# Decode attention over the paged cache: two slots for keys, query and selector, with the next sample's key transposes, key copy and fill issued ahead

A Trainium2 kernel in raw Bass, reviewed for correctness before it was run.

## The reference

~~~python
import math
import jax, jax.numpy as jnp
from jax import lax
import numpy as np
D_MODEL = 1024
BATCH = 1
SEQ = 1024
DEPTH = 2
DEC_BATCH = 8
DEC_SEQ = 1
PAST_LEN = 1024
PAGE_SIZE = 128
S5_WIDTH = D_MODEL // 2
S5_GROUP = 16
S5_GROUPS = S5_WIDTH // S5_GROUP
S5_STATE = 64
MLSTM_WIDTH = D_MODEL - S5_WIDTH
MLSTM_HEAD_DIM = 128
MLSTM_HEADS = MLSTM_WIDTH // MLSTM_HEAD_DIM
MLSTM_CHUNK = 64
ATT_HEAD_DIM = 128
ATT_HEADS = D_MODEL // ATT_HEAD_DIM
ATT_KV_HEADS = 2
ATT_GROUP = ATT_HEADS // ATT_KV_HEADS
ATT_WIDTH = ATT_HEADS * ATT_HEAD_DIM
IDX_HEADS = 8
IDX_DIM = 64
TOPK_MAX = 256
Q_BLOCK = 128
D_FF = 4 * D_MODEL
EPS = 1e-6
IN0_SIZES = (S5_WIDTH, MLSTM_WIDTH, MLSTM_WIDTH, MLSTM_WIDTH, MLSTM_WIDTH, MLSTM_HEADS, MLSTM_HEADS)
IN1_SIZES = (ATT_WIDTH, ATT_KV_HEADS * ATT_HEAD_DIM, ATT_KV_HEADS * ATT_HEAD_DIM, IDX_HEADS * IDX_DIM, IDX_DIM, IDX_HEADS)
IN0_WIDTH = sum(IN0_SIZES)
IN1_WIDTH = sum(IN1_SIZES)
kernel_name = "hybrid_s5_mlstm_dsa_decoder_step"
def split_cols(z, sizes):
    out, start = [], 0
    for s in sizes:
        out.append(z[..., start:start + s])
        start += s
    return out
def rms_norm(x, g):
    xf = x.astype(jnp.float32)
    y = xf * lax.rsqrt(jnp.mean(xf * xf, axis=-1, keepdims=True) + EPS)
    return (y * g.astype(jnp.float32)).astype(x.dtype)
def sq_relu_mlp(x, w_up, w_down):
    h = jax.nn.relu(x @ w_up)
    return (h * h) @ w_down
def s5_scan(u, h_re, h_im, lam_re, lam_im, log_dt, b_re, b_im, c_re, c_im, d_skip, w_glu, b_glu):
    f32 = jnp.float32
    bsz, t, _ = u.shape
    uf = u.astype(f32)
    lam = lax.complex(lam_re.astype(f32), lam_im.astype(f32))
    dt = jnp.exp(log_dt.astype(f32))[:, None]
    lam_bar = jnp.exp(lam * dt)
    b_bar = ((lam_bar - 1.0) / lam)[..., None] * lax.complex(b_re.astype(f32), b_im.astype(f32))
    ug = uf.reshape(bsz, t, S5_GROUPS, S5_GROUP).astype(jnp.complex64)
    bu = jnp.einsum('gpc,btgc->btgp', b_bar, ug)
    h0 = lax.complex(h_re.astype(f32), h_im.astype(f32))
    bu = bu.at[:, 0].add(lam_bar * h0)
    a = jnp.broadcast_to(lam_bar, bu.shape)
    def combine(l, r):
        a_l, b_l = l
        a_r, b_r = r
        return a_l * a_r, a_r * b_l + b_r
    _, hs = lax.associative_scan(combine, (a, bu), axis=1)
    c = lax.complex(c_re.astype(f32), c_im.astype(f32))
    y = jnp.einsum('gcp,btgp->btgc', c, hs).real.reshape(bsz, t, S5_WIDTH) + d_skip.astype(f32) * uf
    y = jax.nn.gelu(y)
    y = y * jax.nn.sigmoid(y @ w_glu.astype(f32) + b_glu.astype(f32))
    h_last = hs[:, -1]
    return y.astype(u.dtype), jnp.real(h_last).astype(h_re.dtype), jnp.imag(h_last).astype(h_im.dtype)
def mlstm_chunkwise(q, k, v, i_pre, f_pre, c0, n0, m0):
    f32 = jnp.float32
    bsz, t, nh, dh = q.shape
    ch = MLSTM_CHUNK if t % MLSTM_CHUNK == 0 else t
    nc = t // ch
    def to_chunks(z):
        z = z.astype(f32).reshape((bsz, nc, ch) + z.shape[2:])
        return jnp.swapaxes(jnp.moveaxis(z, 1, 0), 2, 3)
    qc, kc, vc = to_chunks(q), to_chunks(k) * (dh ** -0.5), to_chunks(v)
    ic = to_chunks(i_pre)
    lfc = jax.nn.log_sigmoid(to_chunks(f_pre))
    causal = jnp.tril(jnp.ones((ch, ch), dtype=bool))
    def step(carry, inp):
        c, n, m = carry
        qj, kj, vj, ij, lfj = inp
        b = jnp.cumsum(lfj, axis=-1)
        dmat = jnp.where(causal, b[..., :, None] - b[..., None, :] + ij[..., None, :], -jnp.inf)
        a = b + m[..., None]
        mj = jnp.maximum(a, jnp.max(dmat, axis=-1))
        w_intra = jnp.exp(dmat - mj[..., None])
        w_inter = jnp.exp(a - mj)
        s = jnp.einsum('bhtd,bhsd->bhts', qj, kj) * w_intra
        num = jnp.einsum('bhts,bhsd->bhtd', s, vj) + w_inter[..., None] * jnp.einsum('bhtk,bhkv->bhtv', qj, c)
        den = jnp.sum(s, axis=-1) + w_inter * jnp.einsum('bhtk,bhk->bht', qj, n)
        h = num / jnp.maximum(jnp.abs(den), jnp.exp(-mj))[..., None]
        m_new = mj[..., -1]
        w_end = jnp.exp(b[..., -1:] - b + ij - m_new[..., None])
        decay = jnp.exp(b[..., -1] + m - m_new)
        c_new = decay[..., None, None] * c + jnp.einsum('bhs,bhsk,bhsv->bhkv', w_end, kj, vj)
        n_new = decay[..., None] * n + jnp.einsum('bhs,bhsk->bhk', w_end, kj)
        return (c_new, n_new, m_new), h
    (c_f, n_f, m_f), hs = lax.scan(step, (c0.astype(f32), n0.astype(f32), m0.astype(f32)), (qc, kc, vc, ic, lfc))
    hs = jnp.swapaxes(jnp.moveaxis(hs, 0, 1), 2, 3).reshape(bsz, t, nh, dh)
    return hs, c_f.astype(c0.dtype), n_f.astype(n0.dtype), m_f.astype(m0.dtype)
def s5_mlstm_mixer(xn, h_re, h_im, c0, n0, m0, w_in, lam_re, lam_im, log_dt, b_re, b_im, c_re, c_im,
                   d_skip, w_glu, b_glu, b_igate, b_fgate, w_out):
    bsz, t, _ = xn.shape
    u, q, k, v, o, ig, fg = split_cols(xn @ w_in, IN0_SIZES)
    y_s5, h_re_new, h_im_new = s5_scan(u, h_re, h_im, lam_re, lam_im, log_dt, b_re, b_im, c_re, c_im,
                                       d_skip, w_glu, b_glu)
    heads = lambda z: z.reshape(bsz, t, MLSTM_HEADS, MLSTM_HEAD_DIM)
    h, c_new, n_new, m_new = mlstm_chunkwise(heads(q), heads(k), heads(v), ig + b_igate, fg + b_fgate, c0, n0, m0)
    y_ml = (jax.nn.sigmoid(o.astype(jnp.float32)) * h.reshape(bsz, t, MLSTM_WIDTH)).astype(xn.dtype)
    y = jnp.concatenate([y_s5, y_ml], axis=-1) @ w_out
    return y, (h_re_new, h_im_new, c_new, n_new, m_new)
def dsa_project(xn, w_in):
    bsz, t, _ = xn.shape
    q, k, v, qi, ki, wi = split_cols(xn @ w_in, IN1_SIZES)
    q = q.reshape(bsz, t, ATT_HEADS, ATT_HEAD_DIM)
    k = k.reshape(bsz, t, ATT_KV_HEADS, ATT_HEAD_DIM)
    v = v.reshape(bsz, t, ATT_KV_HEADS, ATT_HEAD_DIM)
    qi = qi.reshape(bsz, t, IDX_HEADS, IDX_DIM)
    return q, k, v, qi, ki, wi
def dsa_block(q, qi, wi, qpos, ki_all, gather_kv):
    f32 = jnp.float32
    bsz, nq = q.shape[0], q.shape[1]
    s_len = ki_all.shape[1]
    topk = min(TOPK_MAX, s_len // 4)
    logits = jnp.einsum('bqhd,bsd->bqhs', qi.astype(f32), ki_all.astype(f32)) * (IDX_DIM ** -0.5)
    score = jnp.einsum('bqhs,bqh->bqs', jax.nn.relu(logits), wi.astype(f32) * (IDX_HEADS ** -0.5))
    visible = jnp.arange(s_len)[None, :] <= qpos[:, None]
    score = jnp.where(visible[None], score, -jnp.inf)
    _, idx = lax.top_k(score, topk)
    valid = idx <= qpos[None, :, None]
    k_sel, v_sel = gather_kv(idx)
    qg = q.reshape(bsz, nq, ATT_KV_HEADS, ATT_GROUP, ATT_HEAD_DIM).astype(f32)
    att = jnp.einsum('bqgrd,bqkgd->bqgrk', qg, k_sel.astype(f32)) * (ATT_HEAD_DIM ** -0.5)
    att = jnp.where(valid[:, :, None, None, :], att, -jnp.inf)
    p = jax.nn.softmax(att, axis=-1)
    o = jnp.einsum('bqgrk,bqkgd->bqgrd', p, v_sel.astype(f32))
    return o.reshape(bsz, nq, ATT_WIDTH).astype(q.dtype)
def dsa_attend(q, qi, wi, qpos, ki_all, gather_kv, w_out):
    bsz, t = q.shape[0], q.shape[1]
    fn = lambda qb, qib, wib, pb: dsa_block(qb, qib, wib, pb, ki_all, gather_kv)
    if t % Q_BLOCK != 0 or t <= Q_BLOCK:
        out = fn(q, qi, wi, qpos)
    else:
        nb = t // Q_BLOCK
        split = lambda z: jnp.moveaxis(z.reshape((bsz, nb, Q_BLOCK) + z.shape[2:]), 1, 0)
        out = lax.map(lambda a: fn(*a), (split(q), split(qi), split(wi), qpos.reshape(nb, Q_BLOCK)))
        out = jnp.moveaxis(out, 0, 1).reshape(bsz, t, ATT_WIDTH)
    return out @ w_out
def gather_rows(rows, idx):
    return jax.vmap(lambda r, i: r[i])(rows, idx)
def gather_paged(pool, page_table, new_rows, idx):
    past_len = page_table.shape[1] * PAGE_SIZE
    in_past = idx < past_len
    pidx = jnp.minimum(idx, past_len - 1)
    phys = jax.vmap(lambda pt, i: pt[i])(page_table, pidx // PAGE_SIZE)
    from_past = pool[phys, pidx % PAGE_SIZE]
    from_new = gather_rows(new_rows, jnp.clip(idx - past_len, 0, new_rows.shape[1] - 1))
    mask = in_past.reshape(in_past.shape + (1,) * (from_past.ndim - in_past.ndim))
    return jnp.where(mask, from_past, from_new.astype(from_past.dtype))
def setup_inputs(seed: int = 0) -> dict:
    key = jax.random.key(seed)
    ks = iter(jax.random.split(key, 48))
    f32 = jnp.float32
    nrm = lambda shape, scale: jax.random.normal(next(ks), shape, f32) * scale
    n_pages = PAST_LEN // PAGE_SIZE
    n_used = DEC_BATCH * n_pages
    n_phys = n_used + max(1, n_used // 4)
    page_table = jax.random.permutation(next(ks), n_phys)[:n_used].reshape(DEC_BATCH, n_pages).astype(jnp.int32)
    return {
        "x_prompt": nrm((BATCH, SEQ, D_MODEL), 1.0),
        "x_sample": nrm((DEC_BATCH, DEC_SEQ, D_MODEL), 1.0),
        "state_s5_re": nrm((DEC_BATCH, S5_GROUPS, S5_STATE), 0.1),
        "state_s5_im": nrm((DEC_BATCH, S5_GROUPS, S5_STATE), 0.1),
        "state_mlstm_c": nrm((DEC_BATCH, MLSTM_HEADS, MLSTM_HEAD_DIM, MLSTM_HEAD_DIM), MLSTM_HEAD_DIM ** -0.5),
        "state_mlstm_n": nrm((DEC_BATCH, MLSTM_HEADS, MLSTM_HEAD_DIM), MLSTM_HEAD_DIM ** -0.5),
        "state_mlstm_m": nrm((DEC_BATCH, MLSTM_HEADS), 0.5),
        "cache_k": nrm((n_phys, PAGE_SIZE, ATT_KV_HEADS, ATT_HEAD_DIM), 1.0),
        "cache_v": nrm((n_phys, PAGE_SIZE, ATT_KV_HEADS, ATT_HEAD_DIM), 1.0),
        "cache_kidx": nrm((n_phys, PAGE_SIZE, IDX_DIM), 1.0),
        "page_table": page_table,
        "norm_mix": 1.0 + nrm((DEPTH, D_MODEL), 0.01),
        "norm_mlp": 1.0 + nrm((DEPTH, D_MODEL), 0.01),
        "norm_final": 1.0 + nrm((D_MODEL,), 0.01),
        "w_in0": nrm((D_MODEL, IN0_WIDTH), D_MODEL ** -0.5),
        "s5_lam_re": -0.5 + nrm((S5_GROUPS, S5_STATE), 0.01),
        "s5_lam_im": math.pi * jnp.arange(S5_STATE, dtype=f32)[None, :] + nrm((S5_GROUPS, S5_STATE), 0.01),
        "s5_log_dt": jax.random.uniform(next(ks), (S5_GROUPS,), f32, math.log(1e-3), math.log(1e-1)),
        "s5_b_re": nrm((S5_GROUPS, S5_STATE, S5_GROUP), (2 * S5_GROUP) ** -0.5),
        "s5_b_im": nrm((S5_GROUPS, S5_STATE, S5_GROUP), (2 * S5_GROUP) ** -0.5),
        "s5_c_re": nrm((S5_GROUPS, S5_GROUP, S5_STATE), (2 * S5_STATE) ** -0.5),
        "s5_c_im": nrm((S5_GROUPS, S5_GROUP, S5_STATE), (2 * S5_STATE) ** -0.5),
        "s5_d": nrm((S5_WIDTH,), 1.0),
        "w_glu": nrm((S5_WIDTH, S5_WIDTH), S5_WIDTH ** -0.5),
        "b_glu": nrm((S5_WIDTH,), 0.01),
        "b_igate": nrm((MLSTM_HEADS,), 0.1),
        "b_fgate": jnp.linspace(3.0, 6.0, MLSTM_HEADS, dtype=f32) + nrm((MLSTM_HEADS,), 0.01),
        "w_out0": nrm((S5_WIDTH + MLSTM_WIDTH, D_MODEL), (S5_WIDTH + MLSTM_WIDTH) ** -0.5),
        "w_in1": nrm((D_MODEL, IN1_WIDTH), D_MODEL ** -0.5),
        "w_out1": nrm((ATT_WIDTH, D_MODEL), ATT_WIDTH ** -0.5),
        "w_up": nrm((DEPTH, D_MODEL, D_FF), D_MODEL ** -0.5),
        "w_down": nrm((DEPTH, D_FF, D_MODEL), D_FF ** -0.5),
    }
def reference(x_prompt, x_sample, state_s5_re, state_s5_im, state_mlstm_c, state_mlstm_n, state_mlstm_m,
              cache_k, cache_v, cache_kidx, page_table, norm_mix, norm_mlp, norm_final, w_in0, s5_lam_re,
              s5_lam_im, s5_log_dt, s5_b_re, s5_b_im, s5_c_re, s5_c_im, s5_d, w_glu, b_glu, b_igate, b_fgate,
              w_out0, w_in1, w_out1, w_up, w_down):
    bp, tp, _ = x_prompt.shape
    db, ts, _ = x_sample.shape
    past_len = page_table.shape[1] * PAGE_SIZE
    zeros = lambda *shape: jnp.zeros(shape, x_prompt.dtype)
    even_w = (w_in0, s5_lam_re, s5_lam_im, s5_log_dt, s5_b_re, s5_b_im, s5_c_re, s5_c_im, s5_d, w_glu, b_glu,
              b_igate, b_fgate, w_out0)
    hp, hs = x_prompt, x_sample
    for layer in range(DEPTH):
        xp = rms_norm(hp, norm_mix[layer])
        xs = rms_norm(hs, norm_mix[layer])
        if layer % 2 == 0:
            yp, (p_s5_re, p_s5_im, p_c, p_n, p_m) = s5_mlstm_mixer(
                xp, zeros(bp, S5_GROUPS, S5_STATE), zeros(bp, S5_GROUPS, S5_STATE),
                zeros(bp, MLSTM_HEADS, MLSTM_HEAD_DIM, MLSTM_HEAD_DIM), zeros(bp, MLSTM_HEADS, MLSTM_HEAD_DIM),
                zeros(bp, MLSTM_HEADS), *even_w)
            ys, (s_s5_re, s_s5_im, s_c, s_n, s_m) = s5_mlstm_mixer(
                xs, state_s5_re, state_s5_im, state_mlstm_c, state_mlstm_n, state_mlstm_m, *even_w)
        else:
            q, p_k, p_v, qi, p_kidx, wi = dsa_project(xp, w_in1)
            yp = dsa_attend(q, qi, wi, jnp.arange(tp), p_kidx,
                            lambda idx: (gather_rows(p_k, idx), gather_rows(p_v, idx)), w_out1)
            q, s_k, s_v, qi, s_kidx, wi = dsa_project(xs, w_in1)
            ki_past = cache_kidx[page_table].reshape(db, past_len, IDX_DIM)
            ki_all = jnp.concatenate([ki_past, s_kidx.astype(ki_past.dtype)], axis=1)
            ys = dsa_attend(q, qi, wi, past_len + jnp.arange(ts), ki_all,
                            lambda idx: (gather_paged(cache_k, page_table, s_k, idx),
                                         gather_paged(cache_v, page_table, s_v, idx)), w_out1)
        hp = hp + yp
        hs = hs + ys
        hp = hp + sq_relu_mlp(rms_norm(hp, norm_mlp[layer]), w_up[layer], w_down[layer])
        hs = hs + sq_relu_mlp(rms_norm(hs, norm_mlp[layer]), w_up[layer], w_down[layer])
    y_prompt = rms_norm(hp, norm_final)
    y_sample = rms_norm(hs, norm_final)
    return (y_prompt, y_sample, p_s5_re, p_s5_im, p_c, p_n, p_m, p_k, p_v, p_kidx,
            s_s5_re, s_s5_im, s_c, s_n, s_m, s_k, s_v, s_kidx)
_drawn_inputs = setup_inputs
def setup_inputs(seed=0):
    import zlib
    import numpy as np
    out = dict(_drawn_inputs(seed))
    spreads = {}
    factors = {'norm_mlp': 17.418,
     'norm_final': 28.939,
     's5_lam_re': 15.596,
     's5_c_re': 3.028,
     's5_c_im': 2.942,
     'b_glu': 51.467,
     'cache_k': 8.0,
     'cache_v': 8.0,
     'cache_kidx': 8.0,
     'w_out1': 3.133}
    for name, (base, spread) in spreads.items():
        noise = np.random.default_rng([zlib.crc32(name.encode()), seed]).standard_normal(out[name].shape)
        drawn = base * np.exp(spread * noise) if base else spread * noise
        out[name] = __import__('jax').numpy.asarray(drawn.astype(out[name].dtype))
    for name, factor in factors.items():
        out[name] = (out[name] * factor).astype(out[name].dtype)
    return out
~~~

## The kernel before

This version passed the check below.

Parts that the change does not touch are left out, as marked.

~~~python
import math
from contextlib import ExitStack
import concourse.bass as bass
import concourse.mybir as mybir
F32 = mybir.dt.float32
F32R = mybir.dt.float32r
I32 = mybir.dt.int32
ALU = mybir.AluOpType
ACT = mybir.ActivationFunctionType
AX_X = mybir.AxisListType.X
P = 128
D = 1024
KT = D // P
T = 1024
B = 8
N = T + B
CHUNKS = 3
CH = N // CHUNKS
TB = T // P
FF_GROUPS = 4
EPS = 1e-6
S5_W = 512
G = 32
GC = 16
GS = 64
SC = 8
NC = T // SC
RUN = 8
UW = NC + 2 * B
HW = NC + B
MH = 4
DH = 128
MC = 128
NMC = T // MC
AH = 8
KVH = 2
AG = AH // KVH
IH = 8
IDIM = 64
TOPK = 256
PAGE = 128
PAGES = 8
PAST = PAGE * PAGES
NEG = -1e30
class Signal:
    def __init__(self, ctx, nc, name):
        self.sem = ctx.enter_context(nc.semaphore(name))
# ... lines 48 to 54 left out
class Machine:
    def __init__(self, ctx, nc, ins, outs):
        self.nc, self.ctx = nc, ctx
        self.ins, self.outs = ins, outs
        def sb(name, shape, dt=F32):
            return ctx.enter_context(nc.sbuf_tensor(name, shape, dt))
# ... lines 61 to 73 left out
        self.ps_pair = [ctx.enter_context(nc.psum_tensor(f"ps{b}", [P, 1024], F32)) for b in range(4)]
# ... lines 75 to 124 left out
    def tile(self, stack, name, shape, side="left"):
        return stack.enter_context(self.nc.sbuf_tensor(f"{name}{self.layer}", shape, F32, side=side))
def place_wide(m, name="proj"):
    m.proj = m.tile(m.right, name, [P, 20, N], side="right")
def place_in(m, layer):
# ... lines 130 to 133 left out
    if layer == 0:
        m.gates = m.tile(m.right, "gates", [36, 1, N], side="right")
    m.x_hi = m.tile(m.left, "in_x_hi", [P, KT, N])
    m.x_lo = m.tile(m.left, "in_x_lo", [P, KT, N])
    m.w_hi = m.tile(m.left, "in_w_hi", [P, 2, KT, P])
    m.w_lo = m.tile(m.left, "in_w_lo", [P, 2, KT, P])
# ... lines 140 to 144 left out
    m.last_hi = m.tile(m.left, "in_last_hi", [P, KT, m.last_width])
    m.last_lo = m.tile(m.left, "in_last_lo", [P, KT, m.last_width])
    m.sq = [m.proj[:, 8 + i] for i in range(2)]
def place_mixer(m):
    m.left.close()
    m.normed = m.tile(m.mixed, "normed", [P, KT, N])
    m.hidden = m.tile(m.left, "hidden", [P, KT, N])
    m.wts = m.tile(m.left, "wts", [P, 2, KT, P])
    m.s5_small = m.tile(m.left, "s5_small", [P, 1, 2720])
def place_out(m):
    m.left.close()
    m.right.close()
    m.x_hi = m.tile(m.left, "out_x_hi", [P, KT, N])
    m.x_lo = m.tile(m.left, "out_x_lo", [P, KT, N])
    m.w_hi = m.tile(m.left, "out_w_hi", [P, 2, KT, P])
    m.w_lo = m.tile(m.left, "out_w_lo", [P, 2, KT, P])
    wts = m.tile(m.left, "out_wts", [P, 2, KT, P])
    m.raw = m.raw_first = [wts[:, slot] for slot in range(2)]
def place_mlp(m):
    m.left.close()
    m.mixed.close()
    m.x_hi = m.tile(m.left, "mlp_x_hi", [P, KT, N])
    m.x_lo = m.tile(m.left, "mlp_x_lo", [P, KT, N])
    m.h_hi = m.tile(m.left, "mlp_h_hi", [P, KT, N])
    m.h_lo = m.tile(m.left, "mlp_h_lo", [P, KT, N])
    m.w_hi = m.tile(m.left, "mlp_w_hi", [P, 2, KT, P])
    m.w_lo = m.tile(m.left, "mlp_w_lo", [P, 2, KT, P])
    wts = m.tile(m.left, "mlp_wts", [P, 2, KT, P])
    m.raw = m.raw_first = [wts[:, slot] for slot in range(2)]
    m.relu = m.sq = [m.tile(m.left, f"relu_{slot}_", [P, N])[:] for slot in range(2)]
def token_cols(n):
    return slice(n * CH, (n + 1) * CH)
def phase_load_x(m):
# ... lines 178 to 181 left out
    with nc.Block() as block:
# ... lines 183 to 215 left out
        def _(act):
# ... lines 217 to 221 left out
            for k in range(KT):
                act.wait_ge(m.pe_a.sem, m.pe_a.at(k + 1))
                b = m.ps[3 * (k % 2):3 * (k % 2) + 3]
                nc.scalar.copy(m.resid[:, k, 512:T], b[1][:])
                nc.scalar.copy(m.resid[:, k, T:N], b[2][:, 0:B]).then_inc(m.evac_a.sem, 1)
        @block.vector
        def _(dve):
# ... lines 229 to 478 left out
def phase_s5_params(m):
# ... lines 480 to 482 left out
    TWO_PI = 2 * math.pi
# ... lines 484 to 488 left out
    with nc.Block() as block:
# ... lines 490 to 508 left out
        def _(act):
# ... lines 510 to 522 left out
            act.wait_ge(m.dve_c.sem, m.dve_c.at(1))
            nc.scalar.activation(s.tmp[:, 2:4, :], s.tmp[:, 2:4, :], ACT.Sin).then_inc(m.act_c.sem, 1)
        @block.gpsimd
        def _(pool):
# ... lines 527 to 554 left out
        def _(dve):
            V = nc.vector
# ... lines 557 to 576 left out
            dve.wait_ge(m.act_b.sem, m.act_b.at(1))
            dve.wait_ge(m.act_c.sem, m.act_c.at(1))
            V.tensor_tensor(s.bar[:, 0, :], s.tmp[:, 0, :], s.tmp[:, 3, :], ALU.mult)
            V.tensor_tensor(s.bar[:, 1, :], s.tmp[:, 0, :], s.tmp[:, 2, :], ALU.mult)
# ... lines 581 to 663 left out
def phase_s5_states(m):
    nc = m.nc
    s = m.s5
    with nc.Block() as block:
# ... lines 668 to 702 left out
        def _(act):
            def pair(g0, first):
                for slot in range(2):
                    g = g0 + slot
                    act.wait_ge(m.pe_a.sem, m.pe_a.at(g + 1))
                    if not first:
                        act.wait_ge(m.pe_b.sem, m.pe_b.at(g - 1))
                    nc.scalar.copy(s.et[slot], m.ps[slot][:, 0:P]).then_inc(m.act_a.sem, 1)
                for slot in range(2):
                    g = g0 + slot
# ... lines 713 to 781 left out
def phase_s5_outputs(m):
# ... lines 783 to 785 left out
    with nc.Block() as block:
# ... lines 787 to 830 left out
        def _(act):
            nc.scalar.copy(s.starts[0:GS, :, 1:NC], s.h[:, 0, :, 0:NC - 1])
            nc.scalar.copy(s.starts[0:GS, :, NC:HW], s.s0[:, 0].rearrange("p b g -> p g b")).then_inc(m.act_a.sem, 1)
            def kernel_copy(g, slot, first):
                act.wait_ge(m.pe_a.sem, m.pe_a.at(g + 1))
                if not first:
                    act.wait_ge(m.pe_b.sem, m.pe_b.at(g - 1))
                nc.scalar.copy(s.mt[slot], m.ps[slot][:, 0:P]).then_inc(m.act_b.sem, 1)
            for g in range(2):
                kernel_copy(g, g, True)
# ... lines 841 to 844 left out
            nc.scalar.copy(fin_sb[0:G, 0:P], m.ps[4][0:G, 0:P])
            nc.scalar.copy(fin_sb[:, P:P + 4 * GS], m.ps[5][:, 0:4 * GS]).then_inc(m.act_c.sem, 1)
        @block.tensor
        def _(pe):
# ... lines 849 to 888 left out
        def _(sp):
            sp.wait_ge(m.act_c.sem, m.act_c.at(1))
            for part, name in enumerate(("re", "im")):
                sp.dma_start(m.outs["p_s5_" + name].rearrange("b g s -> (b g) s"),
# ... lines 893 to 902 left out
def phase_s5_glu(m):
# ... lines 904 to 910 left out
    with nc.Block() as block:
# ... lines 912 to 922 left out
        def _(dve):
            V = nc.vector
# ... lines 925 to 1009 left out
def phase_ml_gates(m):
    nc = m.nc
    s = ml_tiles(m)
    with nc.Block() as block:
# ... lines 1014 to 1034 left out
        def _(act):
# ... lines 1036 to 1044 left out
            nc.scalar.activation(s.decay_row, s.decay_row, ACT.Exp)
            nc.scalar.activation(s.rows_s, s.rows_s, ACT.Exp).then_inc(m.act_c.sem, 1)
            for h in range(MH):
                nc.scalar.activation(m.proj[:, 16 + h], m.proj[:, 16 + h], ACT.Sigmoid)
        @block.vector
        def _(dve):
            V = nc.vector
# ... lines 1052 to 1095 left out
        def _(pe):
            pe.wait_ge(m.act_c.sem, m.act_c.at(1))
            for c in range(NMC):
                nc.tensor.transpose(m.ps[c // 4][:, (c % 4) * P:(c % 4) * P + P], s.pack[:, c * MC:(c + 1) * MC], m.ident[:])
# ... lines 1100 to 1108 left out
def phase_ml_chunks(m):
# ... lines 1110 to 1113 left out
    W = DH + 1
    heads = lambda bank: bank[:].rearrange("p (h t) -> p h t", h=MH)
    with nc.Block() as block:
# ... lines 1117 to 1185 left out
        def _(act):
            def chunk(c, first):
# ... lines 1188 to 1197 left out
                if first:
                    act.wait_ge(m.pool_b.sem, m.pool_b.at(1))
                nc.scalar.copy(s.v_ext[:, :, 0:DH], heads(ps_v))
                for h in range(MH):
                    last = nc.scalar.mul(s.k_tok[:, h], heads(ps_k)[:, h], cols(2, h))
# ... lines 1203 to 1206 left out
                for h in range(MH):
                    last = nc.scalar.mul(s.inter[:, h], m.ps[4 + h][:, W:2 * W], cols(1, h))
                last.then_inc(m.act_c.sem, 1)
            chunk(0, True)
            with act.Fori(1, NMC) as c:
                chunk(c, False)
            act.wait_ge(m.pe_d.sem, m.pe_d.at(1))
            nc.scalar.copy(s.n_rows[0:MH, 0], ps_a[0:MH, 0:P]).then_inc(m.act_d.sem, 1)
        @block.gpsimd
        def _(pool):
            nc.gpsimd.memset(s.c_state, 0.0)
            nc.gpsimd.memset(s.v_ext, 1.0).then_inc(m.pool_b.sem, 1)
            for c in range(NMC):
                pool.wait_ge(m.act_a.sem, m.act_a.at(c + 1))
                nc.gpsimd.affine_select(out=s.decays, in_=s.decays, compare_op=ALU.is_ge, fill=0.0, base=0,
                                        pattern=[[0, MH], [1, MC]], channel_multiplier=-1).then_inc(m.pool_a.sem, 1)
        @block.vector
        def _(dve):
            V = nc.vector
            def chunk(c, first):
# ... lines 1227 to 1230 left out
                V.scalar_tensor_tensor(s.probs, heads(ps_s), scale, s.decays, ALU.mult, ALU.mult).then_inc(m.dve_a.sem, 1)
                dve.wait_ge(m.act_c.sem, m.act_c.at(c + 1))
                for h in range(MH):
                    last = V.tensor_tensor(s.num[:, h], m.ps[4 + h][:, 0:W], s.inter[:, h], ALU.add)
# ... lines 1235 to 1255 left out
                for half in range(2):
                    turned = m.ps_pair[2 + half][:].rearrange("p (h w) -> p h w", h=2)[:, :, W:W + DH]
                    last = V.tensor_tensor(m.normed[:, 4 + 2 * half:6 + 2 * half, bass.ds(c * MC, MC)], turned,
                                           m.proj[:, 16 + 2 * half:18 + 2 * half, bass.ds(c * MC, MC)], ALU.mult)
# ... lines 1260 to 1265 left out
    m.stored.passed(32)
    for x in (m.pe_a, m.pe_b, m.pe_c, m.act_a, m.act_b, m.act_c, m.pool_a, m.dve_a, m.dve_b, m.dve_c, m.dve_d, m.dve_e):
        x.passed(NMC)
    for x in (m.pe_d, m.act_d, m.pool_b):
        x.passed(1)
def phase_ml_samples(m):
# ... lines 1272 to 1281 left out
    with nc.Block() as block:
# ... lines 1283 to 1332 left out
        def _(act):
# ... lines 1334 to 1349 left out
            act.wait_ge(m.pe_b.sem, m.pe_b.at(1))
            nc.scalar.copy(s.n_rows[0:B * MH, 1], m.ps[2][0:B * MH, 0:P]).then_inc(m.act_b.sem, 1)
        @block.vector
        def _(dve):
            V = nc.vector
# ... lines 1355 to 1408 left out
def phase_out(m, w_name):
# ... lines 1410 to 1413 left out
    with nc.Block() as block:
        @block.scalar
        def _(act):
            act.dma_start(m.resid[:], m.spill).then_inc(m.x_back.sem, 16)
            for k in range(KT):
                nc.scalar.copy(parts(x_hi[:, k]), m.normed[:, k]).then_inc(m.tiles_ready.sem, 1)
        @block.sync
        def _(sp):
# ... lines 1422 to 1457 left out
def phase_mlp(m, layer):
# ... lines 1459 to 1463 left out
    with nc.Block() as block:
# ... lines 1465 to 1503 left out
        def _(act):
            norm_act(act, m, m.g_mlp[layer])
            norm_root(act, m)
            with act.Fori(0, FF_GROUPS * KT // 2) as i:
                for slot in range(2):
# ... lines 1509 to 1512 left out
                    act.drain()
                    nc.scalar.copy(parts(x), m.relu[slot]).then_inc(m.act_a.sem, 1)
        @block.vector
        def _(dve):
# ... lines 1517 to 1554 left out
def phase_final(m):
# ... lines 1556 to 1563 left out
    with nc.Block() as block:
# ... lines 1565 to 1601 left out
        def _(dve):
            V = nc.vector
# ... lines 1604 to 1630 left out
def l1_tiles(m):
    s = m.l1 = Tiles()
    c = Carver(m.hidden[:])
    s.v_tok = c.take(TB, KVH * DH)
    s.score = [c.take(score_width(i)) for i in range(TB)]
    s.samples = m.proj[0:B, 18, :]
# ... lines 1637 to 1641 left out
    s.table = x.take(B * PAGES, parts=1).bitcast(I32)
    s.q_s = x.take(B, AH)
    s.cand = x.take(TB)
    s.cnt = x.take(TB)
# ... lines 1646 to 1651 left out
    s.limit = x.take(TB)
    s.sel = x.take(B, 36, parts=B)
    s.stat = x.take(16)
    return s
def phase_in1(m):
# ... lines 1657 to 1659 left out
    M = IDIM + IH
# ... lines 1661 to 1722 left out
def phase_rows(m):
# ... lines 1724 to 1726 left out
    r = Carver(m.resid[:])
    k_rows = r.take(TB, KVH * DH)
    ki_rows = r.take(TB, IDIM)
    smp = r.take(2 * KVH * DH + IDIM, parts=B)
    x = m.proj
    n_blocks = TB + 1
    with nc.Block() as block:
# ... lines 1734 to 1746 left out
        def _(dve):
            V = nc.vector
            for t in range(TB):
                dve.wait_ge(m.pe_a.sem, m.pe_a.at(t + 1))
                V.tensor_copy(k_rows[:, t], m.ps[2 * (t % 2)][:, 0:KVH * DH])
                V.tensor_copy(ki_rows[:, t], m.ps[4 + t % 2][:, 0:IDIM])
                V.tensor_scalar(s.w_tok[:, t], m.ps[4 + t % 2][:, IDIM:IDIM + IH], (IDIM * IH) ** -0.5, None,
                                ALU.mult).then_inc(m.dve_a.sem, 1)
            dve.wait_ge(m.pe_a.sem, m.pe_a.at(n_blocks))
            V.tensor_copy(smp[:, 0:KVH * DH], m.ps[0][0:B, 0:KVH * DH])
            V.tensor_copy(smp[:, 2 * KVH * DH:], m.ps[4][0:B, 0:IDIM]).then_inc(m.dve_b.sem, 1)
            V.tensor_copy(x[IDIM:P, KI2, 0:T], x[0:IDIM, KI, 0:T])
            V.tensor_scalar(s.w_s, x[IDIM:IDIM + IH, KI, T:N], (IDIM * IH) ** -0.5, None, ALU.mult)
            for half in range(2):
                V.tensor_copy(s.qi_s[:, :, half::2].rearrange("p b t -> p t b"),
                              x[IDIM * half:IDIM * half + IDIM, QIT:QIT + 4, T:N])
            V.tensor_copy(s.q_s.rearrange("p b h -> p h b"), x[:, QT:QT + AH, T:N])
        @block.scalar
        def _(act):
            for t in range(TB):
                act.wait_ge(m.pe_a.sem, m.pe_a.at(t + 1))
                nc.scalar.copy(s.v_tok[:, t], m.ps[2 * (t % 2) + 1][:, 0:KVH * DH]).then_inc(m.act_a.sem, 1)
            act.wait_ge(m.pe_a.sem, m.pe_a.at(n_blocks))
            nc.scalar.copy(smp[:, KVH * DH:2 * KVH * DH], m.ps[1][0:B, 0:KVH * DH]).then_inc(m.act_b.sem, 1)
        @block.gpsimd
        def _(pool):
            for i in range(2):
                nc.gpsimd.memset(s.score[i], 0.0)
            nc.gpsimd.memset(s.sel, 1.0)
            pool.drain()
            for i in range(2):
                nc.gpsimd.affine_select(out=s.score[i], in_=s.score[i], compare_op=ALU.is_ge, fill=NEG, base=P * i,
                                        pattern=[[-1, score_width(i)]], channel_multiplier=1)
            nc.gpsimd.affine_select(out=s.sel, in_=s.sel, compare_op=ALU.is_equal, fill=0.0, base=0,
                                    pattern=[[-1, B], [0, 36]], channel_multiplier=1)
        @block.sync
        def _(sp):
# ... lines 1784 to 1791 left out
            for i, name in enumerate(("s_k", "s_v")):
                sp.dma_start(m.outs[name].rearrange("b a h d -> (b a) (h d)"), smp[:, KVH * DH * i:KVH * DH * (i + 1)]
                             ).then_inc(m.stored.sem, 16)
            sp.dma_start(m.outs["s_kidx"].rearrange("b a d -> (b a) d"), smp[:, 2 * KVH * DH:]).then_inc(m.stored.sem, 16)
            sp.wait_ge(m.stored.sem, m.stored.at(6 * 16))
            sp.wait_ge(m.dma_a.sem, m.dma_a.at(16))
# ... lines 1798 to 1804 left out
def phase_index(m):
# ... lines 1806 to 1811 left out
    with nc.Block() as block:
# ... lines 1813 to 1836 left out
        def _(dve):
            V = nc.vector
# ... lines 1839 to 1849 left out
        def _(pool):
            for i in range(2, TB):
                pool.wait_ge(m.dve_a.sem, m.dve_a.at(IH * (i - 1)))
                diag = s.score[i][:, i * P:(i + 1) * P]
                nc.gpsimd.affine_select(out=diag, in_=diag, compare_op=ALU.is_ge, fill=NEG, base=0,
                                        pattern=[[-1, P]], channel_multiplier=1)
    m.pe_a.passed(len(steps))
    m.act_a.passed(len(steps))
    m.dve_a.passed(len(steps))
def phase_index_samples(m):
# ... lines 1860 to 1862 left out
    pages = [r.take(PAGES, IDIM) for _ in range(2)]
    keys = r.take(PAST + 1, parts=IDIM)
    rect = r.take(PAST + 1, parts=IH)
    row = r.take(PAST + 1, parts=1)
    qi = r.take(IH, parts=IDIM)
    pieces = ((0, 512), (512, 1024), (1024, 1025))
    last_page = m.ins["cache_kidx"].shape[0] - 1
    with nc.Block() as block:
        @block.sync
        def _(sp):
# ... lines 1873 to 1882 left out
            sp.wait_ge(m.dma_c.sem, m.dma_c.at(16 * B))
            sp.dma_start(s.samples[:, 0:PAST + 1], m.score_dram).then_inc(m.dma_d.sem, 16)
            sp.wait_ge(m.dma_d.sem, m.dma_d.at(16))
        @block.tensor
        def _(pe):
            def sample(b, slot, first):
                sem = m.dma_b if slot else m.dma_a
                pe.wait_ge(sem.sem, sem.at((b - slot) * (8 * PAGES) + 16 * PAGES))
# ... lines 1891 to 1897 left out
                for n, (c, e) in enumerate(pieces):
                    last = nc.tensor.matmul(m.ps[2 + n][0:IH, 0:e - c], qi, keys[:, c:e], start=True, stop=True)
                last.then_inc(m.pe_b.sem, 1)
                pe.wait_ge(m.dve_b.sem, m.dve_b.at(b + 1))
# ... lines 1902 to 1906 left out
            for b in range(B):
                sample(b, b % 2, b == 0)
        @block.scalar
        def _(act):
            def sample(b, first):
                act.wait_ge(m.pe_a.sem, m.pe_a.at(b + 1))
                if not first:
                    act.wait_ge(m.pe_b.sem, m.pe_b.at(b))
                for half in range(2):
                    last = nc.scalar.copy(keys[:, 512 * half:512 * half + 512], m.ps[half][0:IDIM, :])
                last.then_inc(m.act_a.sem, 1)
                act.wait_ge(m.pe_c.sem, m.pe_c.at(b + 1))
                if not first:
                    act.wait_ge(m.dma_c.sem, m.dma_c.at(b * 16))
                for n, (c, e) in enumerate(pieces):
                    last = nc.scalar.copy(row[:, c:e], m.ps[5 + n][0:1, 0:e - c])
                last.then_inc(m.act_b.sem, 1)
                act.wait_ge(m.act_b.sem, m.act_b.at(b + 1))
                act.dma_start(m.score_dram[bass.ds(b, 1)], row).then_inc(m.dma_c.sem, 16)
            sample(0, True)
            with act.Fori(1, B) as b:
                sample(b, False)
        @block.vector
        def _(dve):
            V = nc.vector
            def sample(b, first):
                if not first:
                    dve.wait_ge(m.pe_b.sem, m.pe_b.at(b))
                V.tensor_copy(keys[:, PAST:PAST + 1], m.proj[0:IDIM, KI, bass.ds(b + T, 1)])
                V.tensor_copy(qi, s.qi_s[:, bass.ds(b, 1), :].rearrange("p a h -> p (a h)")).then_inc(m.dve_a.sem, 1)
                dve.wait_ge(m.pe_b.sem, m.pe_b.at(b + 1))
# ... lines 1938 to 1942 left out
                last.then_inc(m.dve_b.sem, 1)
            sample(0, True)
            with dve.Fori(1, B) as b:
                sample(b, False)
    m.dma_a.passed(16 * PAGES * B // 2)
    m.dma_b.passed(16 * PAGES * B // 2)
# ... lines 1949 to 1952 left out
def phase_topk(m):
    nc = m.nc
    s = m.l1
    r = Carver(m.resid[:])
    sets = [(0, s.samples[:, 0:PAST + 1], B)] + [(i, s.score[i], P) for i in range(2, TB)]
    by_act = (2, 3, 5, 7)
    marks = [r.take(x.shape[1]) for _, x, _ in sets]
    junk = r.take(PAST + 1)
    equal = r.take(PAST + 1)
    rank = marks[0]
    SIGN = -2 ** 31
    with nc.Block() as block:
# ... lines 1965 to 1974 left out
        def _(dve):
            V = nc.vector
# ... lines 1977 to 2056 left out
def phase_attend(m):
# ... lines 2058 to 2064 left out
    o_tok = [r.take(DH) for _ in range(2)]
    ps_s = [m.ps_pair[0], m.ps_pair[1]]
    ps_t = m.ps_pair[2]
    ps_o, ps_ot = m.ps[6], m.ps[7]
    st = s.stat
    k_t = m.proj
    with nc.Block() as block:
        n_units = TB * AH
        @block.sync
        def _(sp):
# ... lines 2075 to 2079 left out
            for i in range(TB):
                if i == 0:
                    load(0, 0, 0, 0, True)
                    load(1, 1, 1, 0, True)
                with sp.Fori(1 if i == 0 else 0, AH // 2) as j:
                    for slot in range(2):
                        load(i * AH + j * 2 + slot, j * 2 + slot, slot, i, False)
        @block.tensor
        def _(pe):
# ... lines 2089 to 2116 left out
            def turn(n, slot, first):
                pe.wait_ge(m.dve_c.sem, m.dve_c.at(n + 1))
                if not first:
                    pe.wait_ge(m.act_c.sem, m.act_c.at(n))
                nc.tensor.transpose(ps_ot[:, 0:P], o_tok[slot], m.ident[:]).then_inc(m.pe_d.sem, 1)
            for i in range(TB):
                n0 = i * AH
                scores(n0, 0, 0, i, i == 0)
                scores(n0 + 1, 0, 1, i, i == 0)
# ... lines 2126 to 2132 left out
                turn(n0 + 1, 1, False)
                with pe.Fori(1, AH // 2 - 1) as j:
                    for slot in range(2):
                        n = n0 + j * 2 + slot
# ... lines 2137 to 2140 left out
                for slot in range(2):
                    n = n0 + AH - 2 + slot
                    turn_probs(n, slot, i, False)
                    values(n, KVH - 1, i, False)
                    turn(n, slot, False)
        @block.vector
        def _(dve):
            V = nc.vector
# ... lines 2149 to 2173 left out
            for i in range(TB):
                n0 = i * AH
                mask(n0, 0, i, i == 0)
                mask(n0 + 1, 1, i, i == 0)
                with dve.Fori(0, AH // 2 - 1) as j:
                    for slot in range(2):
                        n = n0 + j * 2 + slot
                        copy_t(n, slot, i)
                        norm(n, slot)
                        mask(n + 2, slot, i, False)
                for slot in range(2):
                    n = n0 + AH - 2 + slot
                    copy_t(n, slot, i)
                    norm(n, slot)
        @block.scalar
        def _(act):
            def exps(n, slot, i):
                a = 4 * slot
                w = score_width(i)
                act.wait_ge(m.dve_a.sem, m.dve_a.at(n + 1))
                nc.scalar.activation(masked[slot][:, 0:w], masked[slot][:, 0:w], ACT.Exp, bias=st[:, a + 1:a + 2],
                                     scale=scale, accum_out=st[:, a + 2:a + 3]).then_inc(m.act_a.sem, 1)
            def rest(n, h, slot, i):
                half = (i + 1) // 2
                act.wait_ge(m.pe_b.sem, m.pe_b.at(n + 1))
                act.wait_ge(m.dve_b.sem, m.dve_b.at(n + 1))
                nc.scalar.copy(probs_t[:, half:i + 1].rearrange("p a n -> p (a n)"), ps_t[:, half * P:(i + 1) * P]
                               ).then_inc(m.act_b.sem, 1)
                act.wait_ge(m.pe_d.sem, m.pe_d.at(n + 1))
                nc.scalar.copy(flat(m.normed[:, bass.ds(h, 1), i * P:(i + 1) * P]), ps_ot[:, 0:P]).then_inc(m.act_c.sem, 1)
            for i in range(TB):
                n0 = i * AH
                exps(n0, 0, i)
                exps(n0 + 1, 1, i)
                with act.Fori(0, AH // 2 - 1) as j:
                    for slot in range(2):
                        h = j * 2 + slot
                        rest(n0 + h, h, slot, i)
                        exps(n0 + h + 2, slot, i)
                for slot in range(2):
                    rest(n0 + AH - 2 + slot, AH - 2 + slot, slot, i)
    m.dma_a.passed(16 * n_units // 2)
    m.dma_b.passed(16 * n_units // 2)
    for x in (m.pe_a, m.pe_b, m.pe_c, m.pe_d, m.act_a, m.act_b, m.act_c, m.dve_a, m.dve_b, m.dve_c):
        x.passed(n_units)
def phase_attend_samples(m):
    nc = m.nc
    s = m.l1
    scale = DH ** -0.5
    R = 36
    r = Carver(m.resid[:])
    k_pages = [r.take(PAGES, KVH * DH) for _ in range(2)]
    v_pages = [r.take(PAGES, KVH * DH) for _ in range(2)]
    c = Carver(m.hidden[:])
    keys = c.take(KVH, PAST + 1)
    masked = c.take(PAST + 1, parts=R)
    probs_t = c.take(PAGES, R)
    new_t = c.take(R, parts=1)
    v_news = [c.take(KVH * DH, parts=1) for _ in range(2)]
    q = c.take(AH)
    sel = c.take(R, parts=B)
    pieces = ((0, 512), (512, 1024), (1024, 1025))
    n_pages = m.ins["cache_k"].shape[0]
    st = s.stat
    with nc.Block() as block:
        @block.sync
        def _(sp):
            def load(b, first):
                slot = b % 2
                k_page, v_page, v_new = k_pages[slot], v_pages[slot], v_news[slot]
                k_sem, v_sem = (m.dma_c, m.dma_d) if slot else (m.dma_a, m.dma_b)
                for j in range(PAGES):
                    page = sp.value_load(s.table[0:1, b * PAGES + j:b * PAGES + j + 1], min_val=0, max_val=n_pages - 1)
                    if j == 0 and not first:
                        sp.wait_ge(m.pe_a.sem, m.pe_a.at(b - 1))
                        sp.wait_ge(m.pe_d.sem, m.pe_d.at(b - 1))
                    sp.dma_start(k_page[:, j], m.ins["cache_k"][bass.ds(page, 1)].rearrange("a p h d -> p (a h d)")
                                 ).then_inc(k_sem.sem, 16)
                    sp.dma_start(v_page[:, j], m.ins["cache_v"][bass.ds(page, 1)].rearrange("a p h d -> p (a h d)")
                                 ).then_inc(v_sem.sem, 16)
                sp.dma_start(v_new, m.outs["s_v"][bass.ds(b, 1)].rearrange("b a h d -> (b a) (h d)")).then_inc(v_sem.sem, 16)
            for b in range(B):
                load(b, b < 2)
        @block.tensor
        def _(pe):
            def sample(b, first):
                slot = b % 2
                k_page, v_page, v_new = k_pages[slot], v_pages[slot], v_news[slot]
                k_sem, v_sem = (m.dma_c, m.dma_d) if slot else (m.dma_a, m.dma_b)
                pe.wait_ge(k_sem.sem, k_sem.at((b // 2 + 1) * 16 * PAGES))
                if not first:
                    pe.wait_ge(m.act_a.sem, m.act_a.at(b))
                    pe.wait_ge(m.dve_a.sem, m.dve_a.at(b))
                    pe.wait_ge(m.act_c.sem, m.act_c.at(b))
                for g in range(KVH):
                    for j in range(PAGES):
                        last = nc.tensor.transpose(m.ps_pair[g][:, j * PAGE:(j + 1) * PAGE],
                                                   k_page[:, j, g * DH:(g + 1) * DH], m.ident[:])
                last.then_inc(m.pe_a.sem, 1)
                pe.wait_ge(m.act_a.sem, m.act_a.at(b + 1))
                pe.wait_ge(m.dve_a.sem, m.dve_a.at(b + 1))
                if not first:
                    pe.wait_ge(m.dve_c.sem, m.dve_c.at(b))
                for n, (c0, e) in enumerate(pieces):
                    ps = m.ps[4 + n][:, 0:e - c0]
                    nc.tensor.matmul(ps[0:R], sel, s.samples[:, c0:e], start=True, stop=False, skip_group_check=True)
                    for g in range(KVH):
                        last = nc.tensor.matmul(ps[32 * g:32 * g + AG], q[:, g * AG:(g + 1) * AG], keys[:, g, c0:e],
                                                start=False, stop=True, skip_group_check=True)
                last.then_inc(m.pe_b.sem, 1)
                pe.wait_ge(m.dve_b.sem, m.dve_b.at(b + 1))
                for j in range(PAGES):
                    nc.tensor.transpose(m.ps[7][:, j * R:(j + 1) * R], masked[:, j * PAGE:(j + 1) * PAGE], m.ident[0:R, 0:R])
                nc.tensor.transpose(m.ps[7][0:1, PAGES * R:(PAGES + 1) * R], masked[:, PAST:PAST + 1],
                                    m.ident[0:R, 0:R]).then_inc(m.pe_c.sem, 1)
                pe.wait_ge(m.dve_d.sem, m.dve_d.at(b + 1))
                pe.wait_ge(v_sem.sem, v_sem.at((b // 2 + 1) * 16 * (PAGES + 1)))
                for g in range(KVH):
                    rows = slice(32 * g, 32 * g + AG)
                    out = m.ps[7][:, 384 + AG * g:384 + AG * (g + 1)]
                    for j in range(PAGES):
                        nc.tensor.matmul(out, v_page[:, j, g * DH:(g + 1) * DH], probs_t[:, j, rows], start=(j == 0), stop=False)
                    last = nc.tensor.matmul(out, v_new[:, g * DH:(g + 1) * DH], new_t[:, rows], start=False, stop=True)
                last.then_inc(m.pe_d.sem, 1)
            for b in range(B):
                sample(b, b == 0)
        @block.scalar
        def _(act):
            def sample(b, first):
                act.wait_ge(m.pe_a.sem, m.pe_a.at(b + 1))
                if not first:
                    act.wait_ge(m.pe_b.sem, m.pe_b.at(b))
                for g in range(KVH):
                    last = nc.scalar.copy(keys[:, g, 0:PAST], m.ps_pair[g][:])
                last.then_inc(m.act_a.sem, 1)
                act.wait_ge(m.dve_c.sem, m.dve_c.at(b + 1))
                nc.scalar.activation(masked, masked, ACT.Exp, bias=st[0:R, 1:2], scale=scale,
                                     accum_out=st[0:R, 2:3]).then_inc(m.act_b.sem, 1)
                act.wait_ge(m.pe_d.sem, m.pe_d.at(b + 1))
                nc.scalar.copy(m.normed[:, :, bass.ds(b + T, 1)].rearrange("p h a -> p (h a)"), m.ps[7][:, 384:384 + AH]
                               ).then_inc(m.act_c.sem, 1)
            sample(0, True)
            with act.Fori(1, B) as b:
                sample(b, False)
        @block.vector
        def _(dve):
            V = nc.vector
            def sample(b, first):
                if not first:
                    dve.wait_ge(m.pe_b.sem, m.pe_b.at(b))
                V.tensor_copy(keys[:, :, PAST:PAST + 1], m.proj[:, KT1:KT1 + KVH, bass.ds(b + T, 1)])
                V.tensor_copy(q, s.q_s[:, bass.ds(b, 1), :].rearrange("p a h -> p (a h)"))
                V.tensor_copy(sel, s.sel[:, bass.ds(b, 1), :].rearrange("p a h -> p (a h)")).then_inc(m.dve_a.sem, 1)
                dve.wait_ge(m.pe_b.sem, m.pe_b.at(b + 1))
                if not first:
                    dve.wait_ge(m.pe_c.sem, m.pe_c.at(b))
                for n, (c0, e) in enumerate(pieces):
                    V.tensor_copy(masked[:, c0:e], m.ps[4 + n][0:R, 0:e - c0])
                V.drain()
                V.reduce_max(st[0:R, 0:1], masked, AX_X)
                V.drain()
                V.tensor_scalar(st[0:R, 1:2], st[0:R, 0:1], -scale, None, ALU.mult).then_inc(m.dve_c.sem, 1)
                dve.wait_ge(m.act_b.sem, m.act_b.at(b + 1))
                V.reciprocal(st[0:R, 3:4], st[0:R, 2:3])
                V.drain()
                V.tensor_scalar(masked, masked, st[0:R, 3:4], None, ALU.mult).then_inc(m.dve_b.sem, 1)
                dve.wait_ge(m.pe_c.sem, m.pe_c.at(b + 1))
                if not first:
                    dve.wait_ge(m.pe_d.sem, m.pe_d.at(b))
                V.tensor_copy(new_t, m.ps[7][0:1, PAGES * R:(PAGES + 1) * R])
                V.tensor_copy(probs_t.rearrange("p j r -> p (j r)"), m.ps[7][:, 0:PAGES * R]).then_inc(m.dve_d.sem, 1)
            sample(0, True)
            with dve.Fori(1, B) as b:
                sample(b, False)
    for x in (m.dma_a, m.dma_c):
        x.passed(16 * PAGES * B // 2)
    for x in (m.dma_b, m.dma_d):
        x.passed(16 * (PAGES + 1) * B // 2)
    for x in (m.pe_a, m.pe_b, m.pe_c, m.pe_d, m.act_a, m.act_b, m.act_c, m.dve_a, m.dve_b, m.dve_c, m.dve_d):
        x.passed(B)
PHASES = [phase_load_x, phase_in0, phase_s5_params, phase_s5_states, phase_s5_outputs, phase_s5_glu,
          phase_ml_gates, phase_ml_chunks, phase_ml_samples,
          lambda m: phase_out(m, "w_out0"), lambda m: phase_mlp(m, 0),
          phase_in1, phase_rows, phase_index, phase_index_samples, phase_topk, phase_attend, phase_attend_samples,
          lambda m: phase_out(m, "w_out1"), lambda m: phase_mlp(m, 1), phase_final]
def program(nc, ins, outs):
    with ExitStack() as ctx:
        m = Machine(ctx, nc, ins, outs)
        m.spill = nc.dram_tensor("resid_spill", [P, KT, N], F32).ap()
        m.s5_dram = nc.dram_tensor("s5_by_channel", [S5_W, N], F32).ap()
        m.score_dram = nc.dram_tensor("sample_scores", [B, PAST + 1], F32).ap()
        for phase in PHASES:
            phase(m)
        for stack in (m.left, m.mixed, m.right):
            stack.close()
_INS = ["x_prompt", "x_sample", "state_s5_re", "state_s5_im", "state_mlstm_c", "state_mlstm_n", "state_mlstm_m",
        "cache_k", "cache_v", "cache_kidx", "page_table", "norm_mix", "norm_mlp", "norm_final", "w_in0",
        "s5_lam_re", "s5_lam_im", "s5_log_dt", "s5_b_re", "s5_b_im", "s5_c_re", "s5_c_im", "s5_d", "w_glu",
        "b_glu", "b_igate", "b_fgate", "w_out0", "w_in1", "w_out1", "w_up", "w_down"]
_OUTS = [("y_prompt", (1, 1024, 1024)), ("y_sample", (8, 1, 1024)),
         ("p_s5_re", (1, 32, 64)), ("p_s5_im", (1, 32, 64)), ("p_c", (1, 4, 128, 128)), ("p_n", (1, 4, 128)),
         ("p_m", (1, 4)), ("p_k", (1, 1024, 2, 128)), ("p_v", (1, 1024, 2, 128)), ("p_kidx", (1, 1024, 64)),
         ("s_s5_re", (8, 32, 64)), ("s_s5_im", (8, 32, 64)), ("s_c", (8, 4, 128, 128)), ("s_n", (8, 4, 128)),
         ("s_m", (8, 4)), ("s_k", (8, 1, 2, 128)), ("s_v", (8, 1, 2, 128)), ("s_kidx", (8, 1, 64))]
def kernel(**inputs):
    import numpy as _np
    import concourse.bacc as _bacc
    from concourse import mybir as _mybir
    from concourse.bass_utils import run_bass_kernel_spmd as _run
    nc = _bacc.Bacc("TRN2", target_bir_lowering=False, num_devices=1)
    arrays, ins, outs = {}, {}, {}
    for name in _INS:
        a = _np.ascontiguousarray(inputs[name])
        arrays[f"in_{name}"] = a
        ins[name] = nc.dram_tensor(f"in_{name}", a.shape, _mybir.dt.from_np(a.dtype), kind="ExternalInput").ap()
    for name, shape in _OUTS:
        outs[name] = nc.dram_tensor(f"out_{name}", shape, _mybir.dt.float32, kind="ExternalOutput").ap()
    program(nc, ins, outs)
    r = _run(nc, [arrays], core_ids=[0])
    return tuple(r.results[0][f"out_{name}"] for name, _ in _OUTS)
~~~

## The change

The change overlaps consecutive samples in `phase_attend_samples`. Keys, query columns and the selector each get two slots, so sample b+1 can be prepared while sample b is still in its softmax. The tensor engine transposes the next sample's key pages right after the score matmuls. The scalar engine copies them out after its exponential, and the vector engine fills the last key column, query and selector before it waits for scores. The scalar and vector loops are unrolled by two so that the slot is known when the code is built.

~~~diff
--- before.py
+++ after.py
@@ -2224,15 +2224,15 @@
     r = Carver(m.resid[:])
     k_pages = [r.take(PAGES, KVH * DH) for _ in range(2)]
     v_pages = [r.take(PAGES, KVH * DH) for _ in range(2)]
     c = Carver(m.hidden[:])
-    keys = c.take(KVH, PAST + 1)
+    key_slots = [c.take(KVH, PAST + 1) for _ in range(2)]
     masked = c.take(PAST + 1, parts=R)
     probs_t = c.take(PAGES, R)
     new_t = c.take(R, parts=1)
     v_news = [c.take(KVH * DH, parts=1) for _ in range(2)]
-    q = c.take(AH)
-    sel = c.take(R, parts=B)
+    q_slots = [c.take(AH) for _ in range(2)]
+    sel_slots = [c.take(R, parts=B) for _ in range(2)]
     pieces = ((0, 512), (512, 1024), (1024, 1025))
     n_pages = m.ins["cache_k"].shape[0]
     st = s.stat
     with nc.Block() as block:
@@ -2255,22 +2255,22 @@
             for b in range(B):
                 load(b, b < 2)
         @block.tensor
         def _(pe):
-            def sample(b, first):
-                slot = b % 2
-                k_page, v_page, v_new = k_pages[slot], v_pages[slot], v_news[slot]
-                k_sem, v_sem = (m.dma_c, m.dma_d) if slot else (m.dma_a, m.dma_b)
+            def turn_keys(b):
+                k_page, k_sem = k_pages[b % 2], m.dma_c if b % 2 else m.dma_a
                 pe.wait_ge(k_sem.sem, k_sem.at((b // 2 + 1) * 16 * PAGES))
-                if not first:
+                if b > 0:
                     pe.wait_ge(m.act_a.sem, m.act_a.at(b))
-                    pe.wait_ge(m.dve_a.sem, m.dve_a.at(b))
-                    pe.wait_ge(m.act_c.sem, m.act_c.at(b))
                 for g in range(KVH):
                     for j in range(PAGES):
                         last = nc.tensor.transpose(m.ps_pair[g][:, j * PAGE:(j + 1) * PAGE],
                                                    k_page[:, j, g * DH:(g + 1) * DH], m.ident[:])
                 last.then_inc(m.pe_a.sem, 1)
+            def sample(b, first):
+                slot = b % 2
+                v_page, v_new, v_sem = v_pages[slot], v_news[slot], m.dma_d if slot else m.dma_b
+                keys, q, sel = key_slots[slot], q_slots[slot], sel_slots[slot]
                 pe.wait_ge(m.act_a.sem, m.act_a.at(b + 1))
                 pe.wait_ge(m.dve_a.sem, m.dve_a.at(b + 1))
                 if not first:
                     pe.wait_ge(m.dve_c.sem, m.dve_c.at(b))
@@ -2280,8 +2280,12 @@
                     for g in range(KVH):
                         last = nc.tensor.matmul(ps[32 * g:32 * g + AG], q[:, g * AG:(g + 1) * AG], keys[:, g, c0:e],
                                                 start=False, stop=True, skip_group_check=True)
                 last.then_inc(m.pe_b.sem, 1)
+                if b < B - 1:
+                    turn_keys(b + 1)
+                if not first:
+                    pe.wait_ge(m.act_c.sem, m.act_c.at(b))
                 pe.wait_ge(m.dve_b.sem, m.dve_b.at(b + 1))
                 for j in range(PAGES):
                     nc.tensor.transpose(m.ps[7][:, j * R:(j + 1) * R], masked[:, j * PAGE:(j + 1) * PAGE], m.ident[0:R, 0:R])
                 nc.tensor.transpose(m.ps[7][0:1, PAGES * R:(PAGES + 1) * R], masked[:, PAST:PAST + 1],
@@ -2294,37 +2298,48 @@
                     for j in range(PAGES):
                         nc.tensor.matmul(out, v_page[:, j, g * DH:(g + 1) * DH], probs_t[:, j, rows], start=(j == 0), stop=False)
                     last = nc.tensor.matmul(out, v_new[:, g * DH:(g + 1) * DH], new_t[:, rows], start=False, stop=True)
                 last.then_inc(m.pe_d.sem, 1)
+            turn_keys(0)
             for b in range(B):
                 sample(b, b == 0)
         @block.scalar
         def _(act):
-            def sample(b, first):
+            def copy_keys(b, slot, first):
                 act.wait_ge(m.pe_a.sem, m.pe_a.at(b + 1))
                 if not first:
-                    act.wait_ge(m.pe_b.sem, m.pe_b.at(b))
+                    act.wait_ge(m.pe_b.sem, m.pe_b.at(b - 1))
                 for g in range(KVH):
-                    last = nc.scalar.copy(keys[:, g, 0:PAST], m.ps_pair[g][:])
+                    last = nc.scalar.copy(key_slots[slot][:, g, 0:PAST], m.ps_pair[g][:])
                 last.then_inc(m.act_a.sem, 1)
+            def sample(b, slot, first=False, last=False):
                 act.wait_ge(m.dve_c.sem, m.dve_c.at(b + 1))
                 nc.scalar.activation(masked, masked, ACT.Exp, bias=st[0:R, 1:2], scale=scale,
                                      accum_out=st[0:R, 2:3]).then_inc(m.act_b.sem, 1)
+                if not last:
+                    copy_keys(b + 1, 1 - slot, first)
                 act.wait_ge(m.pe_d.sem, m.pe_d.at(b + 1))
                 nc.scalar.copy(m.normed[:, :, bass.ds(b + T, 1)].rearrange("p h a -> p (h a)"), m.ps[7][:, 384:384 + AH]
                                ).then_inc(m.act_c.sem, 1)
-            sample(0, True)
-            with act.Fori(1, B) as b:
-                sample(b, False)
+            copy_keys(0, 0, True)
+            sample(0, 0, first=True)
+            with act.Fori(0, B // 2 - 1) as i:
+                for slot in (1, 0):
+                    sample(i * 2 + 2 - slot, slot)
+            sample(B - 1, 1, last=True)
         @block.vector
         def _(dve):
             V = nc.vector
-            def sample(b, first):
-                if not first:
-                    dve.wait_ge(m.pe_b.sem, m.pe_b.at(b))
+            def fill(b, slot, first):
+                keys, q, sel = key_slots[slot], q_slots[slot], sel_slots[slot]
+                if not first:
+                    dve.wait_ge(m.pe_b.sem, m.pe_b.at(b - 1))
                 V.tensor_copy(keys[:, :, PAST:PAST + 1], m.proj[:, KT1:KT1 + KVH, bass.ds(b + T, 1)])
                 V.tensor_copy(q, s.q_s[:, bass.ds(b, 1), :].rearrange("p a h -> p (a h)"))
                 V.tensor_copy(sel, s.sel[:, bass.ds(b, 1), :].rearrange("p a h -> p (a h)")).then_inc(m.dve_a.sem, 1)
+            def sample(b, slot, first=False, last=False):
+                if not last:
+                    fill(b + 1, 1 - slot, first)
                 dve.wait_ge(m.pe_b.sem, m.pe_b.at(b + 1))
                 if not first:
                     dve.wait_ge(m.pe_c.sem, m.pe_c.at(b))
                 for n, (c0, e) in enumerate(pieces):
@@ -2341,11 +2356,14 @@
                 if not first:
                     dve.wait_ge(m.pe_d.sem, m.pe_d.at(b))
                 V.tensor_copy(new_t, m.ps[7][0:1, PAGES * R:(PAGES + 1) * R])
                 V.tensor_copy(probs_t.rearrange("p j r -> p (j r)"), m.ps[7][:, 0:PAGES * R]).then_inc(m.dve_d.sem, 1)
-            sample(0, True)
-            with dve.Fori(1, B) as b:
-                sample(b, False)
+            fill(0, 0, True)
+            sample(0, 0, first=True)
+            with dve.Fori(0, B // 2 - 1) as i:
+                for slot in (1, 0):
+                    sample(i * 2 + 2 - slot, slot)
+            sample(B - 1, 1, last=True)
     for x in (m.dma_a, m.dma_c):
         x.passed(16 * PAGES * B // 2)
     for x in (m.dma_b, m.dma_d):
         x.passed(16 * (PAGES + 1) * B // 2)
~~~

## The check

The check is the build for the chip, then a run in the instruction-level simulator with its race detector on. The run must end, and the outputs must be finite and agree with the reference within bounds. The ways it can end:

A. it passes
B. a data race: two accesses to the same memory (SBUF, PSUM or DRAM) that nothing orders, a PSUM bank conflict among them
C. a semaphore race: a wait that different increments can meet, or an increment or clear that is not ordered with a wait and can change what the wait sees
D. deadlock or hang: instructions wait on each other for ever, whether the build finds the cycle, the simulator stops, or the run times out
E. NaN or inf turns up in an output or on the way
F. wrong values: finite, but they differ from the reference by more than the check allows
G. a read of memory that was never written or still holds another tile's data, or an access out of bounds
H. the build refuses the kernel: no space, an operand or instruction that the hardware rules do not allow, or a check of the builder such as low-precision accumulation
I. the chip stops the program with an error

## The review, before the run

**Key slots (most at risk).** The scalar engine writes columns 0:1024, the vector engine writes column 1024, and the tensor engine reads both after `act_a.at(b + 1)` and `dve_a.at(b + 1)`.
- Slot b%2 is next written for sample b+2.
- `copy_keys(b + 2)` and `fill(b + 2)` each wait `m.pe_b.at(b - 1)` with their own b, which is `pe_b >= b+1`. That is exactly the completion of sample b's matmuls.
- `first=True` skips that wait only for samples 0 and 1, whose slots are still unread.
- `q_slots` and `sel_slots` are ordered by the same wait in `fill`.

**Slot parity.** `i * 2 + 2 - slot` over `Fori(0, 3)` and slots (1, 0) gives b = 1, 2, 3, 4, 5, 6. Slot equals b%2 each time. Samples 0 and 7 are peeled. The largest dynamic column is b+1+T = 1031 < 1032, and the largest `q_s` index is 7.

**PSUM banks 0–3.** `turn_keys(b+1)` overwrites `ps_pair[0:2]` while sample b is still open. It waits `act_a.at(b+1)`, so the copy for sample b has finished. The scalar engine reads only after `pe_a.at(b+2)`.

**PSUM bank 7.** The `act_c.at(b)` wait moved from before the key transposes to just before the masked transposes, the first writes to `ps[7]` in a sample. The scalar read of columns 384:392 for sample b-1 is therefore finished. The vector read was already closed by `dve_d` in the previous sample.

New overlaps pair a scalar read of bank 7 with tensor writes to banks 4–6, and a vector read of banks 4–6 with tensor writes to banks 0–3. The Trainium skill's PSUM page says engines collide only on the same bank and quadrant, so these are legal.

**PSUM banks 4–6.** The tensor engine still waits `dve_c.at(b)` before overwriting them.

**masked, st, probs_t, new_t.** These remain single. `masked` is rewritten after `pe_c >= b`. The exponential of b+1 waits `dve_c >= b+2`, which follows sample b's reciprocal on the vector engine. `probs_t` and `new_t` wait `pe_d >= b`. The drains inside the softmax are kept.

**Counts.** `pe_a`, `act_a` and `dve_a` each get 1 + 7 = 8 increments, since the last sample skips preparation. The others get one per sample. All match `x.passed(B)`. `dve_a` can now run one ahead of the tensor engine's wait, but one engine increments it in order, so a given threshold always means the same fill.

**DMA.** `load(b+1)` needs `pe_a >= b` and `pe_d >= b`. When `turn_keys(b+1)` waits inside sample b, samples 0..b-1 are complete, so both hold. `load(b+2)` reuses the semaphore only after `pe_a >= b+1` and `pe_d >= b+1`, past both waits on load b. This avoids the shared-semaphore hazard in the Trainium skill's DMA page.

**Deadlock.**
- In sample b the scalar engine runs exp(b), then `copy_keys(b+1)`, then waits `pe_d >= b+1`.
- The copy needs `pe_a >= b+2`, which the tensor engine signals right after `pe_b`, before it waits for any softmax result of b.
- `act_b` precedes the copy, so `dve_b` is not held up by it.
- `act_c.at(b)` belongs to the scalar engine's previous sample, and needs only `pe_d >= b`, already given.
- No cycle closes.

**Space in `hidden`.**
- Use is 2·2050 + 1025 + 288 + 36 + 512 + 16 + 72 = 6049 words of 8256.
- The layer-1 tiles carve `v_tok` (2048) and the scores from offset 0. Even at (i+1)·128 per score that reaches 6656. `v_tok` and the prompt scores are not read in this phase.
- Any live small tile carved after them lies above 6049.

**Python scoping and initialisation.** `last` is a parameter in the scalar and vector `sample`, and a local in `copy_keys` and `turn_keys`, with no clash. Both key slots are fully written before each read. The arithmetic is unchanged.

**Least trusted place:** the moved `act_c` wait guarding bank 7, together with the carve into `hidden` beside tiles whose definitions are partly omitted. Both close with the numbers above.

Chances: A 91%, B 3%, C 1%, D 1%, E 0.5%, F 1.5%, G 0.5%, H 1%, I 0.5%.

Forecast: A.

## The result

The version passed the check.

## Why

The softmax chain still runs one sample after another. What is new is that three pieces of sample b+1 run inside sample b: `fill`, `turn_keys` and `copy_keys`. The run passed; the causes below are read from the code.

**Two slots.** `fill(b + 1, 1 - slot, first)` stands before the vector engine's `dve.wait_ge(m.pe_b.sem, m.pe_b.at(b + 1))`, so it can run while sample b's matmuls still read `q`, `sel` and column 1024 of `keys`. Only the other slot makes that safe.
- That slot was last read by sample b-1, and `fill` waits `m.pe_b.at(b - 1)` with its own b, which covers those matmuls. The vector engine had already waited for the same count in sample b-1, so this order is given twice.
- Passing `slot` instead of `1 - slot` to `fill` would have let the vector engine write operands that sample b was reading, with nothing to order the two.
- For the scalar engine's columns, `copy_keys(b + 1)` waits for `turn_keys(b + 1)`, which follows sample b's matmuls on the tensor engine.

**Parity.** `sample(i * 2 + 2 - slot, slot)` over slots (1, 0) and i = 0 to 2 gives samples 1 to 6 in order, each in slot b % 2. Slots (0, 1) would have visited sample 2 before 1. The vector engine would then wait in sample 2 for `pe_b` of sample 2, while the tensor engine waits in sample 1 for a `dve_b` that comes later in the vector engine's order.

**Banks 0–3.** `turn_keys(b + 1)` waits `m.act_a.at(b)` with its own b, so the copy of sample b is out. The tensor engine waited for that count before sample b's matmuls too.

**Bank 7.** `m.act_c.at(b)` now stands after `turn_keys` and before the masked transposes, the sample's first writes to `ps[7]`. It covers the scalar read of sample b-1's output. With `at(b + 1)` the tensor engine would wait for a copy that itself waits for `pe_d`, which the tensor engine signals later in that sample: a hang.

**How far ahead.** `load(b + 1)` waits for `pe_a` and `pe_d` at b, so it can run as soon as sample b-1 ends, and `turn_keys(b + 1)` inside sample b can finish. Two samples ahead would not work: the tensor engine in sample b would wait for `load(b + 2)`, which needs `pe_d` at b+1, signalled at the end of sample b.

**Counts.** `pe_a`, `act_a` and `dve_a` each get one increment before the samples and seven inside them, eight in all, as `x.passed(B)` expects.

**Space.** The carve into `hidden` grows from 3955 to 6049 words of 8256. `v_tok` takes 2048 words, and scores 2 to 7 need at least 128·(3+…+8) = 4224, because `phase_index` addresses their diagonal block. So the dead layer-1 region reaches at least 6272.

The evidence does not settle whether the overlap saves time, nor what each redundant wait contributes: no run leaves one out. `Carver` and some tile definitions are among the lines left out, so the space argument assumes that it packs tiles without gaps.

## On a chip

A chip run is not shown. The new overlaps pair accesses to different PSUM banks, which the Trainium skill's PSUM page says engines may make at the same time; a slip there could give a collision error or wrong data. The time gained is also open, since the code and the pass show only order and values.

## The review in hindsight

The forecast was right. The deciding steps were the re-based indices (`fill(b + 2)` and `copy_keys(b + 2)` wait for exactly sample b's matmuls), the parity count over three trips, and the deadlock walk showing that `pe_a` for b+1 is signalled before the tensor engine waits on sample b's softmax.

Two small flaws. The review lists two of the new bank overlaps but omits others. The scalar engine reads banks 0–3 in `copy_keys(b+1)` while the tensor engine may write bank 7 and the vector engine read it. The scalar engine also reads bank 7 for sample b while the tensor engine may already write banks 0–3 in `turn_keys(b+2)` and the vector engine read banks 4–6 for sample b+1. These are safe by the same rule.

It also credits each wait as the thing that orders its pair, without noticing that several are covered by another chain: the vector engine's own earlier `pe_b` wait covers `fill`, and the tensor engine's earlier `act_a` wait covers `turn_keys`. The `act_c` wait, which it listed under its least trusted place, is covered too: the `dve_b` wait right after it follows the exponential of sample b, which the scalar engine runs after copying out sample b-1. No such chain stands in for the second slot of `fill`, the one of the three early steps that can run before the matmuls it must not disturb; the review did rank the key slots most at risk.

## What to carry to other kernels

When work for trip b+1 is pulled into trip b, find each step that can now run before trip b's reader has signalled; each such step needs a second buffer for what that reader reads, and its slot must be counted over every trip and every peeled end. Re-base each moved wait by putting numbers into the callee's own index. Then check that the load feeding the early step can be released by trips already finished, since that bounds how far ahead the work may run.
